# A change to a kernel

A Trainium2 kernel in Tile for eight cores. Each change is traced through the code before it is run; then its result is given, and at the end why.

## The inputs

From the reference program:

~~~python
D_MODEL = 1024
BATCH = 1
SEQ = 512
DEPTH = 1
CHUNK = 64
Q_BLOCK = 128
GLA_HEADS = 4
GLA_DK = 64
GLA_DV = 128
GLA_LOWRANK = 16
GLA_TAU = 16.0
FOX_HEADS = 8
FOX_HD = 64
D_FF = 2816
CONV_W = 3
EPS = 1e-6
GLA_WIDTH = GLA_HEADS * GLA_DV
FOX_WIDTH = FOX_HEADS * FOX_HD
IN_SPLITS = (GLA_HEADS * GLA_DK, GLA_HEADS * GLA_DK, GLA_WIDTH, GLA_WIDTH, GLA_LOWRANK,
             FOX_WIDTH, FOX_WIDTH, FOX_WIDTH, FOX_HEADS, D_MODEL, D_MODEL)
IN_COLS = sum(IN_SPLITS)
IN_OFFSETS = tuple(int(v) for v in np.cumsum(IN_SPLITS)[:-1])
kernel_name = 'hybrid_gla_fox_convffn_block'
_drawn_inputs = setup_float32
def setup_float32(seed: int = 0) -> dict:
    key = jax.random.key(0)
    ks = jax.random.split(key, 20)
    L = DEPTH
    nrm = jax.random.normal
    return {
        'x': nrm(ks[0], (BATCH, SEQ, D_MODEL), jnp.float32),
        'norm_mix_g': 1.0 + 0.02 * nrm(ks[1], (L, D_MODEL), jnp.float32),
        'w_in': nrm(ks[2], (L, D_MODEL, IN_COLS), jnp.float32) * D_MODEL ** -0.5,
        'gla_alpha_w2': nrm(ks[3], (L, GLA_LOWRANK, GLA_HEADS * GLA_DK), jnp.float32) * GLA_LOWRANK ** -0.5,
        'gla_alpha_b': 0.1 * nrm(ks[4], (L, GLA_HEADS * GLA_DK), jnp.float32),
        'gla_out_norm_g': 1.0 + 0.02 * nrm(ks[5], (L, GLA_WIDTH), jnp.float32),
        'fox_forget_b': 3.0 + nrm(ks[6], (L, FOX_HEADS), jnp.float32),
        'fox_q_norm_g': 1.0 + 0.02 * nrm(ks[7], (L, FOX_HD), jnp.float32),
        'fox_k_norm_g': 1.0 + 0.02 * nrm(ks[8], (L, FOX_HD), jnp.float32),
        'gate_b': 0.1 * nrm(ks[9], (L, 2, D_MODEL), jnp.float32),
        'w_gla_branch': nrm(ks[10], (L, GLA_WIDTH, D_MODEL), jnp.float32) * GLA_WIDTH ** -0.5,
        'w_fox_branch': nrm(ks[11], (L, FOX_WIDTH, D_MODEL), jnp.float32) * FOX_WIDTH ** -0.5,
        'w_out': nrm(ks[12], (L, D_MODEL, D_MODEL), jnp.float32) * D_MODEL ** -0.5,
        'norm_ffn_g': 1.0 + 0.02 * nrm(ks[13], (L, D_MODEL), jnp.float32),
        'w_up': nrm(ks[14], (L, D_MODEL, 2 * D_FF), jnp.float32) * D_MODEL ** -0.5,
        'conv_w': nrm(ks[15], (L, CONV_W, D_FF), jnp.float32) * CONV_W ** -0.5,
        'conv_b': 0.02 * nrm(ks[16], (L, D_FF), jnp.float32),
        'w_down': nrm(ks[17], (L, D_FF, D_MODEL), jnp.float32) * D_FF ** -0.5,
        'norm_final_g': 1.0 + 0.02 * nrm(ks[18], (D_MODEL,), jnp.float32),
    }
def setup_float32(seed=0):
    import zlib
    import numpy as np
    out = dict(_drawn_inputs(seed))
    spreads = {}
    factors = {'norm_mix_g': 3.38,
     'gla_alpha_b': 3.805,
     'gla_out_norm_g': 8.0,
     'fox_q_norm_g': 8.0,
     'fox_k_norm_g': 8.0,
     'gate_b': 3.737,
     'norm_ffn_g': 11.284,
     'conv_b': 16.702,
     'norm_final_g': 8.444}
    for name, (base, spread) in spreads.items():
        noise = np.random.default_rng([zlib.crc32(name.encode()), seed]).standard_normal(out[name].shape)
        drawn = base * np.exp(spread * noise) if base else spread * noise
        out[name] = __import__('jax').numpy.asarray(drawn.astype(out[name].dtype))
    for name, factor in factors.items():
        out[name] = (out[name] * factor).astype(out[name].dtype)
    return out
def setup_inputs():
    return {k: jnp.asarray(v).astype(jnp.bfloat16) for k, v in setup_float32(0).items()}
~~~

## The kernel

This version passes the check below.

~~~python
import numpy as np
from concourse import bass, mybir
from concourse.masks import make_identity
FP = mybir.dt.float32
BF = mybir.dt.bfloat16
U8 = mybir.dt.uint8
AF = mybir.ActivationFunctionType
ALU = mybir.AluOpType
GROUPS = [list(range(8))]
ALL8 = ("core_a", "core_b", "hbm")
PAIRS = ("core_a", "core_b")
EPS = 1e-6
FT = (128, 128, 96)
def input_shard_spec():
    return {
        "gla_alpha_w2": (None, None, PAIRS),
        "gla_alpha_b": (None, PAIRS),
        "gla_out_norm_g": (None, PAIRS),
        "fox_forget_b": (None, ALL8),
        "gate_b": (None, None, ALL8),
        "conv_w": (None, None, ALL8),
        "conv_b": (None, ALL8),
    }
def kernel(tc, ins, outs):
    nc = tc.nc
    out = outs[0]
    with (
        tc.sbuf_pool(name="sb", bufs=1) as sb,
        tc.psum_pool(name="ps", bufs=8) as pp,
    ):
        def T(name, shape, dt=BF):
            return sb.tile(shape, dt, name=name)
        def F32(cols=512, parts=128):
            t = sb.tile([128, 512], FP, name="f32", tag="f32", bufs=9)
            return t[:parts, 0:cols]
        def PS(shape=(128, 512), dt=FP):
            return pp.tile(list(shape), dt, name="bank", tag="bank")
        evgate = T("evgate", [128, 8, 2, 64])
        evg = T("evg", [128, 8, 64])
        evf = T("evf", [128, 8, 64])
        evh = T("evh", [128, 8, 8, 64])
        evu = [T(f"evu{i}", [128, 8, 64]) for i in range(3)]
        fin = T("fin", [128, 8, 512])
        nc.scalar.preload_act_table_set("natural_log_exp_and_others")
        x = ins["x"]
        xt = [T(f"xt{t}", [128, 1024]) for t in range(4)]
        for t in range(4):
            nc.sync.dma_start(out=xt[t][:], in_=x[0, t * 128:(t + 1) * 128, :])
        pid = nc.sync.partition_id()
        hp = pid // 2
        wi = ins["w_in"][0].rearrange("(k p) c -> p k c", p=128)
        def wload(dst, off, n):
            nc.sync.dma_start(out=dst, in_=wi[:, :, bass.ds(off, n)])
        wtm = T("wtm", [128, 8, 209])
        wgqk = T("wgqk", [128, 8, 128])
        wfqk = T("wfqk", [128, 8, 128])
        wgr = T("wgr", [128, 8, 128])
        wgt = T("wgt", [128, 8, 2, 128])
        nc.sync.dma_start(out=wtm[:, :, 0:16], in_=wi[:, :, 1536:1552])
        wload(wtm[:, :, 16:17], pid + 3088, 1)
        wload(wtm[:, :, 81:209], hp * 128 + 512, 128)
        wload(wtm[:, :, 17:81], pid * 64 + 2576, 64)
        wload(wgqk[:, :, 0:64], hp * 64, 64)
        wload(wgqk[:, :, 64:128], hp * 64 + 256, 64)
        wload(wfqk[:, :, 0:64], pid * 64 + 1552, 64)
        wload(wfqk[:, :, 64:128], pid * 64 + 2064, 64)
        w2d = T("w2d", [16, 128])
        for h in range(2):
            nc.sync.dma_start(out=w2d[:, h * 64:(h + 1) * 64], in_=ins["gla_alpha_w2"][0])
        wload(wgr[:], hp * 128 + 1024, 128)
        wload(wgt[:, :, 0, :], pid * 128 + 3096, 128)
        wload(wgt[:, :, 1, :], pid * 128 + 4120, 128)
        xsl = T("xsl", [64, 1024])
        nc.sync.dma_start(out=xsl[:], in_=x[0, bass.ds(pid * 64, 64), :])
        wgb = T("wgb", [128, 4, 1024])
        nc.sync.dma_start(out=wgb[:], in_=ins["w_gla_branch"][0].rearrange("(k p) c -> p k c", p=128))
        wfb = T("wfb", [128, 4, 1024])
        nc.sync.dma_start(out=wfb[:], in_=ins["w_fox_branch"][0].rearrange("(k p) c -> p k c", p=128))
        wo = T("wo", [128, 8, 1024])
        nc.sync.dma_start(out=wo[:], in_=ins["w_out"][0].rearrange("(k p) c -> p k c", p=128))
        wu = T("wu", [128, 8, 2, 352])
        wuv = ins["w_up"][0].rearrange("(k p) c -> p k c", p=128)
        nc.sync.dma_start(out=wu[:, :, 0, :], in_=wuv[:, :, bass.ds(pid * 352, 352)])
        nc.sync.dma_start(out=wu[:, :, 1, :], in_=wuv[:, :, bass.ds(pid * 352 + 2816, 352)])
        wd = T("wd", [128, 3, 8, 1024])
        wdv = ins["w_down"][0].rearrange("(r f) c -> f r c", r=8)
        for i in range(3):
            for h in range(2):
                nc.sync.dma_start(out=wd[:FT[i], i, 4 * h:4 * h + 4, :], in_=wdv[i * 128:i * 128 + FT[i], 4 * h:4 * h + 4, :])
        cb = T("cb", [128, 48])
        nc.gpsimd.memset(cb[:], 0.0)
        g = nc.gpsimd.dma_start
        cols = lambda a: a.rearrange("o (k p) -> p (o k)", p=128)
        g(out=cb[:, 0:8], in_=cols(ins["norm_mix_g"]))
        for h in range(2):
            g(out=cb[h * 64:(h + 1) * 64, 27:28], in_=ins["gla_alpha_b"].rearrange("o p -> p o"))
        g(out=cb[:, 29:30], in_=ins["fox_forget_b"].partition_broadcast(128) if False else ins["fox_forget_b"][0:1, :].to_broadcast([128, 1]))
        g(out=cb[0:64, 28:29], in_=ins["fox_q_norm_g"].rearrange("o p -> p o"))
        g(out=cb[64:128, 28:29], in_=ins["fox_k_norm_g"].rearrange("o p -> p o"))
        g(out=cb[:, 24:25], in_=ins["gla_out_norm_g"].rearrange("o p -> p o"))
        g(out=cb[:, 25:27], in_=ins["gate_b"][0].rearrange("g p -> p g"))
        g(out=cb[:, 8:16], in_=cols(ins["norm_ffn_g"]))
        for i in range(3):
            g(out=cb[:FT[i], 30 + 3 * i:33 + 3 * i], in_=ins["conv_w"][0, :, i * 128:i * 128 + FT[i]].rearrange("j p -> p j"))
            g(out=cb[:FT[i], 39 + i:40 + i], in_=ins["conv_b"][:, i * 128:i * 128 + FT[i]].rearrange("o p -> p o"))
        g(out=cb[:, 16:24], in_=ins["norm_final_g"].rearrange("(k p) -> p k", p=128))
        cf = T("cf", [128, 48], FP)
        nc.vector.tensor_copy(cf[:], cb[:])
        nc.vector.tensor_scalar(cf[0:64, 28:29], cf[0:64, 28:29], 0.125, None, op0=ALU.mult)
        nc.vector.tensor_scalar(cf[:, 25:27], cf[:, 25:27], -1.0, None, op0=ALU.mult)
        par = np.zeros((2, 128, 1), np.float32)
        par[0, 0:64] = 1.0
        par[1, 64:128] = 1.0
        ptab = nc.inline_tensor(par, name="parity")
        pmask = T("pmask", [128, 1], FP)
        nc.sync.dma_start(out=pmask[:], in_=ptab[bass.ds(pid % 2, 1), :, :].rearrange("o p f -> (o p) f"))
        ident = T("ident", [128, 128])
        make_identity(nc, ident[:])
        ones = T("ones", [128, 128])
        nc.gpsimd.memset(ones[:], 1.0)
        blk2 = T("blk2", [128, 128])
        nc.gpsimd.memset(blk2[:], 0.0)
        nc.gpsimd.memset(blk2[0:64, 0:64], 1.0)
        nc.gpsimd.memset(blk2[64:128, 64:128], 1.0)
        uo = T("uo", [128, 512])
        nc.gpsimd.memset(uo[:], 1.0)
        nc.gpsimd.affine_select(uo[:, 0:128], uo[:, 0:128], [[1, 128]], ALU.is_ge, 0.0, base=0, channel_multiplier=-1)
        tri = T("tri", [128, 128])
        nc.gpsimd.memset(tri[:], 0.0)
        nc.gpsimd.affine_select(tri[:], tri[:], [[-1, 128]], ALU.is_ge, -1e30, base=0, channel_multiplier=1)
        gmf = T("gmf", [128, 128])
        nc.gpsimd.affine_select(gmf[:], blk2[:], [[1, 128]], ALU.is_ge, 0.0, base=0, channel_multiplier=-1)
        gm = T("gm", [128, 4, 128], U8)
        for j in range(4):
            nc.gpsimd.tensor_copy(gm[:, j, :], gmf[:])
        m01 = T("m01", [128, 512], FP)
        nc.gpsimd.memset(m01[:], 1.0)
        nc.gpsimd.memset(m01[:].rearrange("p (n l) -> p n l", l=64)[:, :, 0:1], 0.0)
        pc = T("pc", [128, 4], FP)
        nc.gpsimd.memset(pc[:, 0:1], EPS)
        nc.gpsimd.memset(pc[0:64, 1:2], 1.0 / 16)
        nc.gpsimd.memset(pc[64:128, 1:2], -1.0 / 16)
        nc.gpsimd.memset(pc[0:64, 2:3], float(np.log(0.125)))
        nc.gpsimd.memset(pc[64:128, 2:3], 0.0)
        epsc = pc[:, 0:1]
        scb = T("scb", [128, 4, 128])
        nc.gpsimd.memset(scb[:], 0.0)
        sendf = T("sendf", [128, 512])
        act = nc.scalar.activation
        vec = nc.vector
        mm = nc.tensor.matmul
        def rsqrt_mean(dst, src, n, tmp):
            act(tmp, src, AF.Ln, bias=pc[0:dst.shape[0], 0:1], scale=1.0 / n)
            act(dst, tmp, AF.Exp, scale=-0.5)
        hT = T("hT", [128, 8, 512])
        junk = T("junk", [128, 1024])
        hn = xt
        st = T("st", [128, 16], FP)
        tmps = []
        for t in range(4):
            act(junk[:], xt[t][:], AF.Square, accum_out=st[:, t:t + 1])
            rsqrt_mean(st[:, 8 + t:9 + t], st[:, t:t + 1], 1024, st[:, 4 + t:5 + t])
            vec.tensor_scalar(hn[t][:], xt[t][:], st[:, 8 + t:9 + t], None, op0=ALU.mult)
            pt = PS([128, 8, 128], BF)
            for k in range(8):
                nc.tensor.transpose(pt[:, k, :], hn[t][:, k * 128:(k + 1) * 128], ident[:])
            vec.tensor_tensor(hT[:, :, t * 128:(t + 1) * 128], pt[:], cf[:, 0:8].unsqueeze(2).to_broadcast([128, 8, 128]), op=ALU.mult)
        tm = T("tm", [128, 4, 209])
        vd = T("vd", [128, 4, 2, 64])
        ffc = T("ffc", [128, 4], FP)
        for t in range(4):
            p = PS([128, 209])
            for k in range(8):
                mm(p[:], lhsT=hT[:, k, t * 128:(t + 1) * 128], rhs=wtm[:, k, :], start=(k == 0), stop=(k == 7))
            act(tm[:, t, 0:209], p[:], AF.Copy)
            vec.tensor_copy(vd[:, t], p[:, 17:81].unsqueeze(1).to_broadcast([128, 2, 64]))
            vec.tensor_scalar(ffc[:, t:t + 1], p[:, 16:17], cf[:, 29:30], None, op0=ALU.add)
        def proj(w):
            p = PS()
            for k in range(8):
                mm(p[:], lhsT=w[:, k, :], rhs=hT[:, k, :], start=(k == 0), stop=(k == 7))
            return p
        glrT = T("glrT", [16, 512])
        pg = PS([16, 512], BF)
        for t in range(4):
            nc.tensor.transpose(pg[:, t * 128:(t + 1) * 128], tm[:, t, 0:16], ident[:])
        vec.tensor_copy(glrT[:], pg[:])
        pa = PS()
        mm(pa[:], lhsT=w2d[:], rhs=glrT[:], start=True, stop=True)
        ga = F32()
        gb = F32()
        gc = F32()
        ab = cf[:, 27:28]
        act(ga[:], pa[:], AF.Abs, bias=ab)
        vec.tensor_scalar(gb[:], pa[:], ab, 0.0, op0=ALU.add, op1=ALU.min)
        act(ga[:], ga[:], AF.Exp, scale=-1.0)
        act(ga[:], ga[:], AF.Ln, bias=1.0)
        vec.tensor_tensor(gb[:], gb[:], ga[:], op=ALU.subtract)
        vec.tensor_tensor_scan(gc[:], m01[:], gb[:], 0.0, op0=ALU.mult, op1=ALU.add)
        ge = F32()
        act(ge[:], gc[:], AF.Exp, scale=pc[:, 1:2], bias=pc[:, 2:3])
        gd = T("gd", [64, 8], FP)
        act(gd[:], gc[0:64, :].rearrange("p (n l) -> p n l", l=64)[:, :, 63], AF.Exp, scale=1.0 / 16)
        pgqk = proj(wgqk)
        qe = T("qe", [64, 512])
        ke = T("ke", [64, 512])
        kd = T("kd", [64, 512])
        vec.tensor_tensor(qe[:], pgqk[0:64, :], ge[0:64, :], op=ALU.mult)
        vec.tensor_tensor(ke[:], pgqk[64:128, :], ge[64:128, :], op=ALU.mult)
        nc.gpsimd.tensor_tensor(kd[:].rearrange("p (n l) -> p n l", l=64), ke[:].rearrange("p (n l) -> p n l", l=64),
                                gd[:].unsqueeze(2).to_broadcast([64, 8, 64]), op=ALU.mult)
        pfqk = proj(wfqk)
        fsq = T("fsq", [128, 512])
        act(fsq[:], pfqk[:], AF.Square)
        pss = PS()
        mm(pss[:], lhsT=blk2[:], rhs=fsq[:], start=True, stop=True)
        fr = F32()
        act(fr[:], pss[:], AF.Ln, bias=epsc, scale=1.0 / 64)
        act(fr[:], fr[:], AF.Exp, scale=-0.5)
        qT = T("qT", [64, 512])
        kT = T("kT", [64, 512])
        vec.scalar_tensor_tensor(qT[:], pfqk[0:64, :], cf[0:64, 28:29], fr[0:64, :], op0=ALU.mult, op1=ALU.mult)
        vec.scalar_tensor_tensor(kT[:], pfqk[64:128, :], cf[64:128, 28:29], fr[64:128, :], op0=ALU.mult, op1=ALU.mult)
        fl = T("fl", [128, 4, 4], FP)
        fh = T("fh", [128, 4])
        flo = T("flo", [128, 4])
        act(fl[:, 0, :], ffc[:], AF.Abs)
        act(fl[:, 1, :], fl[:, 0, :], AF.Exp, scale=-1.0)
        act(fl[:, 2, :], fl[:, 1, :], AF.Ln, bias=1.0)
        vec.scalar_tensor_tensor(fl[:, 3, :], ffc[:], 0.0, fl[:, 2, :], op0=ALU.min, op1=ALU.subtract)
        vec.tensor_scalar(fh[:], fl[:, 3, :], -1.0, None, op0=ALU.mult)
        vec.scalar_tensor_tensor(flo[:], fl[:, 3, :], -1.0, fh[:], op0=ALU.mult, op1=ALU.subtract)
        pcB = PS()
        for j in range(4):
            for i, s in enumerate((fh, flo)):
                mm(pcB[:, j * 128:], lhsT=s[:, j:j + 1].to_broadcast([128, 128]), rhs=uo[:, 0:512 - 128 * j],
                   start=(j == 0 and i == 0), stop=(j == 3 and i == 1), skip_group_check=True)
        cB = F32()
        act(cB[:], pcB[:], AF.Copy)
        lg = [F32((t + 1) * 128) for t in range(4)]
        pm = [T(f"pm{t}", [128, (t + 1) * 128]) for t in range(4)]
        pT = [T(f"pT{t}", [128, t + 1, 128]) for t in range(4)]
        dg = [T(f"dg{t}", [128, 128]) for t in range(4)]
        fs = T("fs", [128, 4, 4], FP)
        poT = PS()
        for t in range(4):
            w = (t + 1) * 128
            s = PS([128, w])
            mm(s[:], lhsT=qT[:, t * 128:w], rhs=kT[:, 0:w], start=True, stop=False, skip_group_check=True)
            mm(s[:, t * 128:w], lhsT=ident[:], rhs=tri[:], start=False, stop=True, skip_group_check=True)
            vec.tensor_tensor_reduce(lg[t][:], s[:], cB[:, 0:w], 1.0, -3e38, ALU.add, ALU.max, accum_out=fs[:, 0, t:t + 1])
            vec.tensor_scalar(fs[:, 1, t:t + 1], fs[:, 0, t:t + 1], -1.0, None, op0=ALU.mult)
            act(pm[t][:], lg[t][:], AF.Exp, bias=fs[:, 1, t:t + 1], accum_out=fs[:, 2, t:t + 1])
            vec.reciprocal(fs[:, 3, t:t + 1], fs[:, 2, t:t + 1])
            vec.tensor_scalar(dg[t][:], ident[:], fs[:, 3, t:t + 1], None, op0=ALU.mult)
            pp_t = PS([128, t + 1, 128])
            for j in range(t + 1):
                mm(pp_t[:, j, :], lhsT=pm[t][:, j * 128:(j + 1) * 128], rhs=dg[t][:], start=True, stop=True)
            act(pT[t][:], pp_t[:], AF.Copy)
            for j in range(t + 1):
                mm(poT[:, t * 128:w], lhsT=vd[:, j].rearrange("p a d -> p (a d)"), rhs=pT[t][:, j, :], start=(j == 0), stop=(j == t), skip_group_check=True)
        vec.tensor_scalar(sendf[:], poT[:], pmask[:, 0:1], None, op0=ALU.mult)
        gv = lambda t, lo=0, hi=128: tm[lo:hi, t, 81:209]
        pkd = PS([128, 4, 64], BF)
        for t in range(4):
            nc.tensor.transpose(pkd[:, t, :], kd[:, t * 128:(t + 1) * 128], ident[0:64, 0:64])
        kdt = T("kdt", [128, 4, 64])
        vec.tensor_copy(kdt[:], pkd[:])
        pkv = [PS([64, 4, 128]), PS([64, 4, 128])]
        for n in range(7):
            b = (n % 2) * 64
            mm(pkv[n % 2][:, n // 2, :], lhsT=kdt[b:b + 64, n // 2, :], rhs=gv(n // 2, b, b + 64), start=True, stop=True)
        S = F32(256, 64).rearrange("p (n d) -> p n d", n=2)
        Sb = T("Sb", [64, 7, 128])
        vec.tensor_copy(S[:, 0, :], pkv[0][:, 0, :])
        nc.gpsimd.tensor_copy(Sb[:, 0, :], S[:, 0, :])
        for n in range(1, 7):
            vec.scalar_tensor_tensor(S[:, n % 2, :], S[:, 1 - n % 2, :], gd[:, n:n + 1], pkv[n % 2][:, n // 2, :], op0=ALU.mult, op1=ALU.add)
            nc.gpsimd.tensor_copy(Sb[:, n, :], S[:, n % 2, :])
        psc = PS([128, 4, 128])
        for t in range(4):
            mm(psc[:, t, :], lhsT=ke[:, t * 128:(t + 1) * 128], rhs=qe[:, t * 128:(t + 1) * 128], start=True, stop=True)
        vec.copy_predicated(scb[:], gm[:], psc[:])
        pog = PS()
        for t in range(4):
            mm(pog[:, t * 128:(t + 1) * 128], lhsT=gv(t), rhs=scb[:, t, :], start=(t == 0), stop=False, skip_group_check=True)
        for n in range(1, 8):
            mm(pog[:, n * 64:(n + 1) * 64], lhsT=Sb[:, n - 1, :], rhs=qe[:, n * 64:(n + 1) * 64], start=False, stop=(n == 7), skip_group_check=True)
        gsq = T("gsq", [128, 512])
        act(gsq[:], pog[:], AF.Square)
        pgs = PS()
        mm(pgs[:], lhsT=ones[:], rhs=gsq[:], start=True, stop=True)
        grs = F32()
        act(grs[:], pgs[:], AF.Ln, bias=epsc, scale=1.0 / 128)
        act(grs[:], grs[:], AF.Exp, scale=-0.5)
        pgr = proj(wgr)
        sl = F32()
        act(sl[:], pgr[:], AF.Exp, scale=-1.0)
        act(sl[:], sl[:], AF.Ln, bias=1.0)
        act(sl[:], sl[:], AF.Exp, scale=-1.0)
        vec.tensor_tensor(sl[:], pgr[:], sl[:], op=ALU.mult)
        sendgt = T("sendgt", [128, 8, 2, 64])
        for i in range(2):
            p = PS()
            for k in range(8):
                mm(p[:], lhsT=wgt[:, k, i, :], rhs=hT[:, k, :], start=(k == 0), stop=(k == 7))
            e = F32()
            act(e[:], p[:], AF.Exp, scale=-1.0, bias=cf[:, 25 + i:26 + i])
            act(e[:], e[:], AF.Ln, bias=1.0)
            act(sendgt[:, :, i, :], e[:].rearrange("p (s t) -> p s t", t=64), AF.Exp, scale=-1.0)
        sendg = T("sendg", [128, 512])
        go = F32()
        vec.scalar_tensor_tensor(go[:], pog[:], cf[:, 24:25], grs[:], op0=ALU.mult, op1=ALU.mult)
        vec.tensor_tensor(sendg[:], go[:], sl[:], op=ALU.mult)
        pxs = PS([128, 8, 64], BF)
        for k in range(8):
            nc.tensor.transpose(pxs[:, k, :], xsl[:, k * 128:(k + 1) * 128], ident[0:64, 0:64])
        xs = T("xs", [128, 8, 64])
        vec.tensor_copy(xs[:], pxs[:])
        s3 = lambda a: a.rearrange("p (s t) -> p s t", t=64)
        shared = [evgate[:], evg[:], evf[:], evh[:], fin[:]] + [e[:] for e in evu]
        with tc.collective(replica_groups=GROUPS, shared_outs=shared, sems=8) as cc:
            A2A = "R p S f -> S p R f"
            def a2a(i, dst, src, pat=A2A):
                inc = cc.remote_dma_broadcast_einops(dst, src, remote_sem=cc.sems[i], rearrange=pat)
                cc.wait_inc(cc.sems[i], inc, acquire=[dst])
            a2a(0, evf[:], s3(sendf[:]))
            a2a(1, evgate[:].rearrange("p r i t -> p r (i t)"), sendgt[:].rearrange("p s i t -> p s (i t)"))
            a2a(2, evg[:], s3(sendg[:]))
            of = T("of", [128, 4, 64])
            vec.tensor_tensor(of[:], evf[:, 0::2, :], evf[:, 1::2, :], op=ALU.add)
            psf = PS([128, 8, 64])
            for m in range(8):
                for j in range(4):
                    mm(psf[:, m, :], lhsT=wfb[:, j, m * 128:(m + 1) * 128], rhs=of[:, j, :], start=(j == 0), stop=(j == 3))
            psg = PS([128, 8, 64])
            y = T("y", [128, 8, 64])
            yf = F32().rearrange("p (k t) -> p k t", t=64)
            yg = F32().rearrange("p (k t) -> p k t", t=64)
            vec.tensor_tensor(yf[:], psf[:], evgate[:, :, 1, :], op=ALU.mult)
            for m in range(8):
                for j in range(4):
                    mm(psg[:, m, :], lhsT=wgb[:, j, m * 128:(m + 1) * 128], rhs=evg[:, 2 * j, :], start=(j == 0), stop=(j == 3))
            vec.tensor_tensor(yg[:], psg[:], evgate[:, :, 0, :], op=ALU.mult)
            vec.tensor_tensor(y[:], yf[:], yg[:], op=ALU.add)
            px = PS([128, 8, 64])
            for k in range(8):
                for m in range(8):
                    mm(px[:, m, :], lhsT=wo[:, k, m * 128:(m + 1) * 128], rhs=y[:, k, :],
                       start=(k == 0 and m == 0), stop=(k == 7), skip_group_check=True)
            xn = T("xn", [128, 8, 64], FP)
            vec.tensor_tensor(xn[:], px[:], xs[:], op=ALU.add)
            xq = T("xq", [128, 8, 64])
            act(xq[:], xn[:], AF.Square)
            pxq = PS([128, 64])
            for k in range(8):
                mm(pxq[:], lhsT=ones[:], rhs=xq[:, k, :], start=(k == 0), stop=(k == 7))
            xr = T("xr", [128, 64], FP)
            act(xr[:], pxq[:], AF.Ln, bias=epsc, scale=1.0 / 1024)
            act(xr[:], xr[:], AF.Exp, scale=-0.5)
            xg = F32().rearrange("p (k t) -> p k t", t=64)
            vec.tensor_tensor(xg[:], xn[:], cf[:, 8:16].unsqueeze(2).to_broadcast([128, 8, 64]), op=ALU.mult)
            h2 = T("h2", [128, 8, 64])
            vec.tensor_tensor(h2[:], xg[:], xr[:].unsqueeze(1).to_broadcast([128, 8, 64]), op=ALU.mult)
            inc = cc.remote_dma_broadcast_einops(evh[:].rearrange("p r k t -> p r (k t)"), h2[:].rearrange("p k t -> p (k t)"),
                                                 remote_sem=cc.sems[3], repeat="R p f -> S p R f")
            cc.wait_inc(cc.sems[3], inc, acquire=[evh[:]])
            nc.scalar.preload_act_table_set("gelu_apprx_tanh_and_others")
            for i in range(3):
                F = FT[i]
                ps = []
                for j in range(2):
                    p = PS([F, 8, 64])
                    for k in range(8):
                        mm(p[:], lhsT=wu[:, k, j, i * 128:i * 128 + F], rhs=evh[:, :, k, :], start=(k == 0), stop=(k == 7))
                    ps.append(p[:].rearrange("p r t -> p (r t)"))
                a, v = ps
                w = lambda j: cf[:F, 30 + 3 * i + j:31 + 3 * i + j]
                c = F32(512, F)
                act(c[:], a, AF.Identity, scale=w(2), bias=cf[:F, 39 + i:40 + i])
                vec.scalar_tensor_tensor(c[:, 1:], a[:, 0:511], w(1), c[:, 1:], op0=ALU.mult, op1=ALU.add)
                vec.scalar_tensor_tensor(c[:, 2:], a[:, 0:510], w(0), c[:, 2:], op0=ALU.mult, op1=ALU.add)
                act(c[:], c[:], AF.Gelu_apprx_tanh)
                u = T(f"u{i}", [F, 512])
                vec.tensor_tensor(u[:], c[:], v, op=ALU.mult)
                a2a(4 + i, evu[i][:F], s3(u[:]))
            pd = PS([128, 8, 64])
            for i in range(3):
                F = FT[i]
                for r in range(8):
                    for m in range(8):
                        mm(pd[:, m, :], lhsT=wd[:F, i, r, m * 128:(m + 1) * 128], rhs=evu[i][:F, r, :],
                           start=(i == 0 and r == 0 and m == 0), stop=(i == 2 and r == 7), skip_group_check=True)
            z = F32().rearrange("p (k t) -> p k t", t=64)
            vec.tensor_tensor(z[:], pd[:], xn[:], op=ALU.add)
            zq = T("zq", [128, 8, 64])
            act(zq[:], z[:], AF.Square)
            pzq = PS([128, 1])
            for h in range(2):
                for k in range(8):
                    mm(pzq[h * 64:(h + 1) * 64], lhsT=zq[:, k, :], rhs=ones[:, 0:1], start=(k == 0), stop=(k == 7))
            zr = T("zr", [128, 2], FP)
            rsqrt_mean(zr[:, 1:2], pzq[:], 1024, zr[:, 0:1])
            zg = T("zg", [128, 8, 64])
            vec.tensor_tensor(zg[:], z[:], cf[:, 16:24].unsqueeze(2).to_broadcast([128, 8, 64]), op=ALU.mult)
            pz = PS([128, 512], BF)
            for k in range(8):
                h = k // 4
                nc.tensor.transpose(pz[h * 64:(h + 1) * 64, (k % 4) * 128:(k % 4 + 1) * 128], zg[:, k, :], ident[:])
            zo = T("zo", [128, 512])
            vec.tensor_scalar(zo[:], pz[:], zr[:, 1:2], None, op0=ALU.mult)
            inc = cc.remote_dma_broadcast_einops(fin[:], zo[:], remote_sem=cc.sems[7], repeat="R p f -> S p R f")
            cc.wait_inc(cc.sems[7], inc, acquire=[fin[:]])
        for h in range(2):
            nc.sync.dma_start(out=out[0].rearrange("(r p) f -> p r f", p=64)[:, :, h * 512:(h + 1) * 512], in_=fin[h * 64:(h + 1) * 64])
~~~

## The check

Each version is built for the chip and then run in the instruction-level simulator with its race detector on. The run must end, and the outputs must be finite and agree with the reference within bounds. A version can fail by a data race, a semaphore race, a deadlock, NaN or inf, wrong values, a read of memory that it has not written, or a refusal by the build. The simulator fills memory that was never written with NaN and refuses most reads of bytes that still belong to an earlier tile. Tile gives a tile its slot at its first write; tiles of one tag take their slots in the order in which the code first writes them, while other ready work may be reordered; a deadlock over slots is found when the kernel is built. The race detector takes semaphore waits and drains, with what follows from them, as order. Queue order serves between TensorE's matmuls and transposes, except in the row-tile case below; on another engine it does not order a compute instruction's write after an earlier compute instruction's read, whatever the distance. It also counts as data races, when nothing orders them, two engines on one PSUM bank and 32-partition quadrant, reads included; two matmuls from different row tiles of one tiling mode into one bank and quadrant; and two Pool instructions in which different Q7 cores both read or both write the same 16 partitions, the cores being counted from each operand's start partition. A wait on an engine's compute instruction covers its earlier compute instructions. Most reads of SBUF or PSUM bytes last written under another tensor's name are refused, padding included.

## Change 1, to the kernel above

~~~diff
--- before.py
+++ after.py
@@ -42,6 +42,17 @@
         evu = [T(f"evu{i}", [128, 8, 64]) for i in range(3)]
         fin = T("fin", [128, 8, 512])
         nc.scalar.preload_act_table_set("natural_log_exp_and_others")
+        ident = T("ident", [128, 128])
+        make_identity(nc, ident[:])
+        cg = T("cg", [128, 8])
+        cc_ab = T("cab", [128, 1])
+        c1 = T("c1", [128, 3])
+        cgate = T("cgate", [128, 2])
+        c2 = T("c2", [128, 32])
+        nc.gpsimd.memset(c2[:], 0.0)
+        nc.scalar.dma_start(out=cg[:], in_=ins["norm_mix_g"].rearrange("o (k p) -> p (o k)", p=128))
+        for h in range(2):
+            nc.scalar.dma_start(out=cc_ab[h * 64:(h + 1) * 64, :], in_=ins["gla_alpha_b"].rearrange("o p -> p o"))
         x = ins["x"]
         xt = [T(f"xt{t}", [128, 1024]) for t in range(4)]
         for t in range(4):
@@ -87,65 +98,67 @@
         for i in range(3):
             for h in range(2):
                 nc.sync.dma_start(out=wd[:FT[i], i, 4 * h:4 * h + 4, :], in_=wdv[i * 128:i * 128 + FT[i], 4 * h:4 * h + 4, :])
-        cb = T("cb", [128, 48])
-        nc.gpsimd.memset(cb[:], 0.0)
         g = nc.gpsimd.dma_start
         cols = lambda a: a.rearrange("o (k p) -> p (o k)", p=128)
-        g(out=cb[:, 0:8], in_=cols(ins["norm_mix_g"]))
-        for h in range(2):
-            g(out=cb[h * 64:(h + 1) * 64, 27:28], in_=ins["gla_alpha_b"].rearrange("o p -> p o"))
-        g(out=cb[:, 29:30], in_=ins["fox_forget_b"].partition_broadcast(128) if False else ins["fox_forget_b"][0:1, :].to_broadcast([128, 1]))
-        g(out=cb[0:64, 28:29], in_=ins["fox_q_norm_g"].rearrange("o p -> p o"))
-        g(out=cb[64:128, 28:29], in_=ins["fox_k_norm_g"].rearrange("o p -> p o"))
-        g(out=cb[:, 24:25], in_=ins["gla_out_norm_g"].rearrange("o p -> p o"))
-        g(out=cb[:, 25:27], in_=ins["gate_b"][0].rearrange("g p -> p g"))
-        g(out=cb[:, 8:16], in_=cols(ins["norm_ffn_g"]))
-        for i in range(3):
-            g(out=cb[:FT[i], 30 + 3 * i:33 + 3 * i], in_=ins["conv_w"][0, :, i * 128:i * 128 + FT[i]].rearrange("j p -> p j"))
-            g(out=cb[:FT[i], 39 + i:40 + i], in_=ins["conv_b"][:, i * 128:i * 128 + FT[i]].rearrange("o p -> p o"))
-        g(out=cb[:, 16:24], in_=ins["norm_final_g"].rearrange("(k p) -> p k", p=128))
-        cf = T("cf", [128, 48], FP)
-        nc.vector.tensor_copy(cf[:], cb[:])
-        nc.vector.tensor_scalar(cf[0:64, 28:29], cf[0:64, 28:29], 0.125, None, op0=ALU.mult)
-        nc.vector.tensor_scalar(cf[:, 25:27], cf[:, 25:27], -1.0, None, op0=ALU.mult)
+        col = lambda a: a.rearrange("o p -> p o")
+        g(out=c1[:, 0:1], in_=ins["fox_forget_b"][0:1, :].to_broadcast([128, 1]))
+        g(out=c1[0:64, 1:2], in_=col(ins["fox_q_norm_g"]))
+        g(out=c1[64:128, 1:2], in_=col(ins["fox_k_norm_g"]))
+        g(out=c1[:, 2:3], in_=col(ins["gla_out_norm_g"]))
         par = np.zeros((2, 128, 1), np.float32)
         par[0, 0:64] = 1.0
         par[1, 64:128] = 1.0
         ptab = nc.inline_tensor(par, name="parity")
         pmask = T("pmask", [128, 1], FP)
         nc.sync.dma_start(out=pmask[:], in_=ptab[bass.ds(pid % 2, 1), :, :].rearrange("o p f -> (o p) f"))
-        ident = T("ident", [128, 128])
-        make_identity(nc, ident[:])
+        cgf = T("cgf", [128, 8], FP)
+        nc.vector.tensor_copy(cgf[:], cg[:])
+        abf = T("abf", [128, 1], FP)
+        nc.vector.tensor_copy(abf[:], cc_ab[:])
+        c1f = T("c1f", [128, 3], FP)
+        nc.vector.tensor_copy(c1f[:], c1[:])
+        nc.vector.tensor_scalar(c1f[0:64, 1:2], c1f[0:64, 1:2], 0.125, None, op0=ALU.mult)
+        fb, gqk, gout = c1f[:, 0:1], c1f[:, 1:2], c1f[:, 2:3]
+        gbf = T("gbf", [128, 2], FP)
+        nc.vector.tensor_scalar(gbf[:], cgate[:], -1.0, None, op0=ALU.mult)
         ones = T("ones", [128, 128])
-        nc.gpsimd.memset(ones[:], 1.0)
+        nc.vector.memset(ones[:], 1.0)
         blk2 = T("blk2", [128, 128])
-        nc.gpsimd.memset(blk2[:], 0.0)
-        nc.gpsimd.memset(blk2[0:64, 0:64], 1.0)
-        nc.gpsimd.memset(blk2[64:128, 64:128], 1.0)
+        nc.vector.memset(blk2[:], 0.0)
+        nc.vector.memset(blk2[0:64, 0:64], 1.0)
+        nc.vector.memset(blk2[64:128, 64:128], 1.0)
+        m01 = T("m01", [128, 512])
+        nc.vector.memset(m01[:], 1.0)
+        nc.vector.memset(m01[:].rearrange("p (n l) -> p n l", l=64)[:, :, 0:1], 0.0)
+        pc = T("pc", [128, 4], FP)
+        nc.vector.memset(pc[:, 0:1], EPS)
+        nc.vector.memset(pc[0:64, 1:2], 1.0 / 16)
+        nc.vector.memset(pc[64:128, 1:2], -1.0 / 16)
+        nc.vector.memset(pc[0:64, 2:3], float(np.log(0.125)))
+        nc.vector.memset(pc[64:128, 2:3], 0.0)
+        epsc = pc[:, 0:1]
+        scb = T("scb", [128, 4, 128])
+        nc.vector.memset(scb[:], 0.0)
         uo = T("uo", [128, 512])
-        nc.gpsimd.memset(uo[:], 1.0)
-        nc.gpsimd.affine_select(uo[:, 0:128], uo[:, 0:128], [[1, 128]], ALU.is_ge, 0.0, base=0, channel_multiplier=-1)
+        nc.vector.memset(uo[:, 128:512], 1.0)
+        nc.gpsimd.affine_select(uo[:, 0:128], ones[:], [[1, 128]], ALU.is_ge, 0.0, base=0, channel_multiplier=-1)
         tri = T("tri", [128, 128])
-        nc.gpsimd.memset(tri[:], 0.0)
-        nc.gpsimd.affine_select(tri[:], tri[:], [[-1, 128]], ALU.is_ge, -1e30, base=0, channel_multiplier=1)
+        zer = T("zer", [128, 128])
+        nc.vector.memset(zer[:], 0.0)
+        nc.gpsimd.affine_select(tri[:], zer[:], [[-1, 128]], ALU.is_ge, -1e30, base=0, channel_multiplier=1)
         gmf = T("gmf", [128, 128])
         nc.gpsimd.affine_select(gmf[:], blk2[:], [[1, 128]], ALU.is_ge, 0.0, base=0, channel_multiplier=-1)
         gm = T("gm", [128, 4, 128], U8)
-        for j in range(4):
-            nc.gpsimd.tensor_copy(gm[:, j, :], gmf[:])
-        m01 = T("m01", [128, 512], FP)
-        nc.gpsimd.memset(m01[:], 1.0)
-        nc.gpsimd.memset(m01[:].rearrange("p (n l) -> p n l", l=64)[:, :, 0:1], 0.0)
-        pc = T("pc", [128, 4], FP)
-        nc.gpsimd.memset(pc[:, 0:1], EPS)
-        nc.gpsimd.memset(pc[0:64, 1:2], 1.0 / 16)
-        nc.gpsimd.memset(pc[64:128, 1:2], -1.0 / 16)
-        nc.gpsimd.memset(pc[0:64, 2:3], float(np.log(0.125)))
-        nc.gpsimd.memset(pc[64:128, 2:3], 0.0)
-        epsc = pc[:, 0:1]
-        scb = T("scb", [128, 4, 128])
-        nc.gpsimd.memset(scb[:], 0.0)
+        nc.vector.tensor_copy(gm[:], gmf[:].unsqueeze(1).to_broadcast([128, 4, 128]))
         sendf = T("sendf", [128, 512])
+        g(out=cgate[:], in_=ins["gate_b"][0].rearrange("g p -> p g"))
+        g(out=c2[:, 0:8], in_=cols(ins["norm_ffn_g"]))
+        for i in range(3):
+            g(out=c2[:FT[i], 16 + 3 * i:19 + 3 * i], in_=ins["conv_w"][0, :, i * 128:i * 128 + FT[i]].rearrange("j p -> p j"))
+            g(out=c2[:FT[i], 25 + i:26 + i], in_=ins["conv_b"][:, i * 128:i * 128 + FT[i]].rearrange("o p -> p o"))
+        g(out=c2[:, 8:16], in_=ins["norm_final_g"].rearrange("(k p) -> p k", p=128))
+        c2f = T("c2f", [128, 32], FP)
+        nc.vector.tensor_copy(c2f[:], c2[:])
         act = nc.scalar.activation
         vec = nc.vector
         mm = nc.tensor.matmul
@@ -164,7 +177,7 @@
             pt = PS([128, 8, 128], BF)
             for k in range(8):
                 nc.tensor.transpose(pt[:, k, :], hn[t][:, k * 128:(k + 1) * 128], ident[:])
-            vec.tensor_tensor(hT[:, :, t * 128:(t + 1) * 128], pt[:], cf[:, 0:8].unsqueeze(2).to_broadcast([128, 8, 128]), op=ALU.mult)
+            vec.tensor_tensor(hT[:, :, t * 128:(t + 1) * 128], pt[:], cgf[:].unsqueeze(2).to_broadcast([128, 8, 128]), op=ALU.mult)
         tm = T("tm", [128, 4, 209])
         vd = T("vd", [128, 4, 2, 64])
         ffc = T("ffc", [128, 4], FP)
@@ -174,7 +187,7 @@
                 mm(p[:], lhsT=hT[:, k, t * 128:(t + 1) * 128], rhs=wtm[:, k, :], start=(k == 0), stop=(k == 7))
             act(tm[:, t, 0:209], p[:], AF.Copy)
             vec.tensor_copy(vd[:, t], p[:, 17:81].unsqueeze(1).to_broadcast([128, 2, 64]))
-            vec.tensor_scalar(ffc[:, t:t + 1], p[:, 16:17], cf[:, 29:30], None, op0=ALU.add)
+            vec.tensor_scalar(ffc[:, t:t + 1], p[:, 16:17], fb, None, op0=ALU.add)
         def proj(w):
             p = PS()
             for k in range(8):
@@ -190,7 +203,7 @@
         ga = F32()
         gb = F32()
         gc = F32()
-        ab = cf[:, 27:28]
+        ab = abf[:, 0:1]
         act(ga[:], pa[:], AF.Abs, bias=ab)
         vec.tensor_scalar(gb[:], pa[:], ab, 0.0, op0=ALU.add, op1=ALU.min)
         act(ga[:], ga[:], AF.Exp, scale=-1.0)
@@ -219,8 +232,8 @@
         act(fr[:], fr[:], AF.Exp, scale=-0.5)
         qT = T("qT", [64, 512])
         kT = T("kT", [64, 512])
-        vec.scalar_tensor_tensor(qT[:], pfqk[0:64, :], cf[0:64, 28:29], fr[0:64, :], op0=ALU.mult, op1=ALU.mult)
-        vec.scalar_tensor_tensor(kT[:], pfqk[64:128, :], cf[64:128, 28:29], fr[64:128, :], op0=ALU.mult, op1=ALU.mult)
+        vec.scalar_tensor_tensor(qT[:], pfqk[0:64, :], gqk[0:64], fr[0:64, :], op0=ALU.mult, op1=ALU.mult)
+        vec.scalar_tensor_tensor(kT[:], pfqk[64:128, :], gqk[64:128], fr[64:128, :], op0=ALU.mult, op1=ALU.mult)
         fl = T("fl", [128, 4, 4], FP)
         fh = T("fh", [128, 4])
         flo = T("flo", [128, 4])
@@ -305,12 +318,12 @@
             for k in range(8):
                 mm(p[:], lhsT=wgt[:, k, i, :], rhs=hT[:, k, :], start=(k == 0), stop=(k == 7))
             e = F32()
-            act(e[:], p[:], AF.Exp, scale=-1.0, bias=cf[:, 25 + i:26 + i])
+            act(e[:], p[:], AF.Exp, scale=-1.0, bias=gbf[:, i:i + 1])
             act(e[:], e[:], AF.Ln, bias=1.0)
             act(sendgt[:, :, i, :], e[:].rearrange("p (s t) -> p s t", t=64), AF.Exp, scale=-1.0)
         sendg = T("sendg", [128, 512])
         go = F32()
-        vec.scalar_tensor_tensor(go[:], pog[:], cf[:, 24:25], grs[:], op0=ALU.mult, op1=ALU.mult)
+        vec.scalar_tensor_tensor(go[:], pog[:], gout, grs[:], op0=ALU.mult, op1=ALU.mult)
         vec.tensor_tensor(sendg[:], go[:], sl[:], op=ALU.mult)
         pxs = PS([128, 8, 64], BF)
         for k in range(8):
@@ -359,7 +372,7 @@
             act(xr[:], pxq[:], AF.Ln, bias=epsc, scale=1.0 / 1024)
             act(xr[:], xr[:], AF.Exp, scale=-0.5)
             xg = F32().rearrange("p (k t) -> p k t", t=64)
-            vec.tensor_tensor(xg[:], xn[:], cf[:, 8:16].unsqueeze(2).to_broadcast([128, 8, 64]), op=ALU.mult)
+            vec.tensor_tensor(xg[:], xn[:], c2f[:, 0:8].unsqueeze(2).to_broadcast([128, 8, 64]), op=ALU.mult)
             h2 = T("h2", [128, 8, 64])
             vec.tensor_tensor(h2[:], xg[:], xr[:].unsqueeze(1).to_broadcast([128, 8, 64]), op=ALU.mult)
             inc = cc.remote_dma_broadcast_einops(evh[:].rearrange("p r k t -> p r (k t)"), h2[:].rearrange("p k t -> p (k t)"),
@@ -375,9 +388,9 @@
                         mm(p[:], lhsT=wu[:, k, j, i * 128:i * 128 + F], rhs=evh[:, :, k, :], start=(k == 0), stop=(k == 7))
                     ps.append(p[:].rearrange("p r t -> p (r t)"))
                 a, v = ps
-                w = lambda j: cf[:F, 30 + 3 * i + j:31 + 3 * i + j]
+                w = lambda j: c2f[:F, 16 + 3 * i + j:17 + 3 * i + j]
                 c = F32(512, F)
-                act(c[:], a, AF.Identity, scale=w(2), bias=cf[:F, 39 + i:40 + i])
+                act(c[:], a, AF.Identity, scale=w(2), bias=c2f[:F, 25 + i:26 + i])
                 vec.scalar_tensor_tensor(c[:, 1:], a[:, 0:511], w(1), c[:, 1:], op0=ALU.mult, op1=ALU.add)
                 vec.scalar_tensor_tensor(c[:, 2:], a[:, 0:510], w(0), c[:, 2:], op0=ALU.mult, op1=ALU.add)
                 act(c[:], c[:], AF.Gelu_apprx_tanh)
@@ -402,7 +415,7 @@
             zr = T("zr", [128, 2], FP)
             rsqrt_mean(zr[:, 1:2], pzq[:], 1024, zr[:, 0:1])
             zg = T("zg", [128, 8, 64])
-            vec.tensor_tensor(zg[:], z[:], cf[:, 16:24].unsqueeze(2).to_broadcast([128, 8, 64]), op=ALU.mult)
+            vec.tensor_tensor(zg[:], z[:], c2f[:, 8:16].unsqueeze(2).to_broadcast([128, 8, 64]), op=ALU.mult)
             pz = PS([128, 512], BF)
             for k in range(8):
                 h = k // 4
~~~

### Trace

1. The hunks in order.
- Hunk 1 (after `preload_act_table_set`): `ident` is built earlier; new tiles `cg` [128,8], `cc_ab` (named "cab") [128,1], `c1` [128,3], `cgate` [128,2], `c2` [128,32]; a GpSimd memset of `c2`; three DMAs from the scalar queue into `cg` and `cc_ab`.
- Hunk 2 (constants): `cb` and `cf` go. `c1` is loaded from the gpsimd queue. Vector copies make `cgf`, `abf`, `c1f`; a Vector `tensor_scalar` makes `gbf`. `ones`, `blk2`, `m01` (now bf16), `pc`, `scb` are set by Vector. `uo` and `tri` come from `affine_select` with other inputs, with a new tile `zer`. `gm` is one Vector copy. The loads of `cgate` and `c2` and the copy to `c2f` stand at the end.
- Remaining hunks: uses of `cf` become `cgf`, `fb`, `abf`, `gqk`, `gbf`, `gout`, `c2f`. No semaphore or PSUM tile changes.

2. Norm gain and alpha bias. `cg` is written by `nc.scalar.dma_start(out=cg[:], ...)` in full, [128,8] against 1024 = 8 x 128 elements. `cc_ab` is written in two halves, h=0 partitions 0-63 and h=1 partitions 64-127, each from the 64-element shard. `tensor_copy(cgf[:], cg[:])` and `tensor_copy(abf[:], cc_ab[:])` come later in the code, so Tile records a dependency on each DMA. The reader `cgf[:].unsqueeze(2).to_broadcast([128, 8, 128])` has the same shape as the old `cf[:, 0:8]`. Settled by the text order of write and read.

3. `c1`. Column 0 gets the forget bias on 128 partitions; column 1 gets q gain on 0:64 and k gain on 64:128; column 2 gets `gla_out_norm_g` with 128 elements per pair shard. Every byte is written before `tensor_copy(c1f[:], c1[:])`. The 0.125 factor then lands on `c1f[0:64, 1:2]`, as it did on the old column 28. The views `fb`, `gqk`, `gout` select columns 0, 1, 2, and `gqk[0:64]` and `gqk[64:128]` match the partitions of `fr`. Nothing is missing here.

4. `cgate` and `gbf`. The question is who writes `cgate` before its first read.
- The tile call: `cgate = T("cgate", [128, 2])` in hunk 1. It writes nothing.
- The only memset in that hunk is `nc.gpsimd.memset(c2[:], 0.0)`, which touches `c2` alone.
- The first access: `nc.vector.tensor_scalar(gbf[:], cgate[:], -1.0, None, op0=ALU.mult)`, right after the `fb, gqk, gout` line.
- The only write: `g(out=cgate[:], in_=ins["gate_b"][0].rearrange("g p -> p g"))`, placed after `sendf = T("sendf", [128, 512])`, some thirty lines further down.
So the read of all 128 x 2 elements precedes the sole write in code order. Tile tracks dependencies through the access history in the order in which instructions are written. At the time of the `tensor_scalar` that history holds no write of `cgate`, so no read-after-write edge can arise. The later DMA becomes a write after a read and has to wait for the Vector instruction, which fixes the wrong order on every schedule rather than leaving it to chance.

5. Does anything else supply those bytes? A tile gets its slot at its first write, and `cgate` has had none when it is read. The pool has `bufs=1` and each such tile has its own name as tag, so no earlier generation of `cgate` exists either. Were the read executed, memory never written holds NaN. `gbf` would then be NaN and flow through `act(e[:], p[:], AF.Exp, scale=-1.0, bias=gbf[:, i:i + 1])` into `sendgt`, over the exchange to `evgate`, and to the output. The fault itself is the read of unwritten memory, met before any of that. This one stays open as a failure.

6. `c2` and `c2f`. The memset of 32 columns comes first, then columns 0:8 (ffn gain), 16 to 24 (for i=0, 16:19; i=1, 19:22; i=2, 22:25), 25 to 27 (conv bias), 8:16 (final gain). For i=2 only 96 partitions are loaded, and the memset covers the rest. `tensor_copy(c2f[:], c2[:])` follows all of them. Readers: `c2f[:F, 16 + 3 * i + j:17 + 3 * i + j]` for i=2, j=2 reads column 24; bias column 27 for i=2; 0:8 and 8:16 as loaded. The indices agree.

7. The Vector-built constants. `ones` is set before `affine_select(uo[:, 0:128], ones[:], ...)`; the rest, `uo[:, 128:512]`, is set by its own memset, so 512 columns are covered. `zer` is set to 0 before `tri` is made from it. `blk2` is complete before `gmf`. Are Pool cores reading bytes of other cores? Each select reads and writes the same partitions, so core k stays on 16k to 16k+15. `gm` is [128,4,128] from `gmf` broadcast on the middle dimension, bf16 values 0 and 1 into U8, on Vector; this copy reads SBUF only. Fills on `pc` start at partitions 0 and 64 and give the values as before. No fault shows.

8. `m01` as bf16. It holds 1.0 and 0.0, both exact in bf16; `tensor_tensor_scan(gc[:], m01[:], gb[:], ...)` mixes bf16 and fp32 inputs. The Trainium skill gives VectorE an fp32 computation inside, with stream elements converted on load, so the products are unchanged. Both inputs start at partition 0, hence in one quadrant.

9. Early `ident`, the scalar-queue DMAs and space. The transposes read `ident` far later. A plain load from the ACT queue is an ordinary issue of DMA. In SBUF `m01` shrinks by 1024 bytes per partition, while the new small tiles and `zer` add less, even roughly, so space gives no concern.

10. Weighing. The single fault found is in step 4: `gbf` is computed from `cgate` before `gate_b` is loaded into it. It is certain on every schedule, because the dependency graph places the DMA after the read. NaN in the outputs would only be its consequence, and a refusal at build over a tile without a slot would be another form of the same fault. The forecast is a read of never-written memory.

Verdict before the run: it reads memory that it has not written, or goes out of bounds (chance of passing: 3 in 100).

### Result

The version read memory that it had not written, or went out of bounds.

~~~text
concourse.bass_interp.WorkerFailure: Worker process crashed during simulation: 1 (exit code 1), 2 (exit code 1), 3 (exit code 1), 4 (exit code 1), 5 (exit code 1), 6 (exit code 1), 7 (exit code 1), 8 (exit code 1)
Worker 1 raised RuntimeError: Attempt to read data for sbuf tensor cgate_117 (id: 18) accessed memory that's uninitialized
(The other workers' errors are in this exception's `raised`, and on stderr.)
~~~

## Trying a fix

Step 4 found this fault: the uninitialized sbuf tensor `cgate_117` in the message is `cgate`, read into `gbf` ahead of its `gate_b` load. The repair must put the read after the load; moving the `gbf` lines keeps the late load the change wanted.

~~~diff
--- before.py
+++ after.py
@@ -120,6 +120,4 @@
         nc.vector.tensor_scalar(c1f[0:64, 1:2], c1f[0:64, 1:2], 0.125, None, op0=ALU.mult)
         fb, gqk, gout = c1f[:, 0:1], c1f[:, 1:2], c1f[:, 2:3]
-        gbf = T("gbf", [128, 2], FP)
-        nc.vector.tensor_scalar(gbf[:], cgate[:], -1.0, None, op0=ALU.mult)
         ones = T("ones", [128, 128])
         nc.vector.memset(ones[:], 1.0)
@@ -160,4 +158,6 @@
         c2f = T("c2f", [128, 32], FP)
         nc.vector.tensor_copy(c2f[:], c2[:])
+        gbf = T("gbf", [128, 2], FP)
+        nc.vector.tensor_scalar(gbf[:], cgate[:], -1.0, None, op0=ALU.mult)
         act = nc.scalar.activation
         vec = nc.vector
~~~

The DMA fills both columns of `cgate` on 128 partitions, and the moved `tensor_scalar` now follows it in code order, so Tile makes it wait. `gbf` is still written long before the gate activations read it. No tile or byte is added. What remains is a second fault that the crash hid, such as in the bf16 `m01` scan or the U8 `gm` copy; both look sound, so that risk is small. Chance of passing: 91 in 100.

The patched version passed the check.

The run confirms that no second fault hid behind the crash: the bf16 `m01` and the U8 `gm` copy pass with the rest, though no run tested either alone. The patched version was not run on a chip. The patch cures the fault and adds no data dependency beyond the needed wait on the load. It gives up no part of the change; directly below the `cgate` load would serve too.

## Why change 1 failed

Tile derives order from the accesses in the order in which the code writes them, so a read with no earlier write has nothing to wait for, and a load written below it becomes a write after a read. In the first kernel the loads of `cb`, columns 25 and 26 included, preceded the copy to `cf` and its negation; that order protected them.

On a chip (not run) the negation would take whatever bytes the slot held, since the load is ordered after it. The gate bias in `act(e[:], p[:], AF.Exp, scale=-1.0, bias=gbf[:, i:i + 1])` would then be wrong. This follows from the code.

The trace in hindsight. Step 4 decided the case, and step 5 rightly excluded any other source of those bytes. The run settles the doubt in step 10 between a build refusal and a read of unwritten memory: the program was built, and every worker crashed in simulation. Step 10's "another form of the same fault" at build was a guess. The pass of the patched version supports the closings of steps 2, 3, 6, 7, 8 and 9 under the check. Step 9's space estimate holds: `m01` gives back 1024 bytes per partition, while `zer` takes 256 and the small tiles little.

To carry over. When loads or other writes are moved, as when one packed constant tile is split, check for each tile that every byte a reader takes is written above that reader in the code, because Tile makes a write below it wait for the reader.
